# A change to a kernel

A Trainium2 kernel in Tile. Each change is traced through the code before it is run; then its result is given, and at the end why.

## The inputs

From the reference program:

~~~python
D_MODEL = 1024
BATCH = 1
SEQ = 1024
DEPTH = 2
CHUNK = 64
D_MIX = D_MODEL
GROUP_W = D_MIX // 4
NORM_EPS = 1e-6
MASK_VALUE = -1e30
GATE_FLOOR = 1e-20
A_KERNEL = 31
B_HEADS = 4
B_DK = GROUP_W // B_HEADS
B_DV = GROUP_W // B_HEADS
C_HEADS = 4
C_HEADDIM = GROUP_W // C_HEADS
C_GROUPS = 2
C_STATE = 128
C_CONV = 4
C_XBC = GROUP_W + 2 * C_GROUPS * C_STATE
D_HEADS = 4
D_Q_RANK = 256
D_KV_RANK = 128
D_NOPE = 64
D_ROPE = 32
D_VDIM = GROUP_W // D_HEADS
ROPE_THETA = 10000.0
Q_BLOCK = 128
IN_SPLITS = (GROUP_W, GROUP_W, GROUP_W,
             GROUP_W, GROUP_W, GROUP_W, GROUP_W,
             C_XBC, C_HEADS, GROUP_W,
             D_Q_RANK, D_KV_RANK, D_ROPE, GROUP_W)
N_IN = sum(IN_SPLITS)
kernel_name = 'hymba_style_streaming_hybrid_trunk'
~~~

The reference program's inputs, by name, type and shape:

~~~text
x: float32 [1, 1024, 1024]
positions: int32 [1, 1024]
pre_norm_g: float32 [2, 1024]
post_norm_g: float32 [2, 1024]
w_in: float32 [2, 1024, 3492]
w_out: float32 [2, 1024, 1024]
a_dw_w: float32 [2, 31, 256]
a_dw_b: float32 [2, 256]
a_ln_g: float32 [2, 256]
a_ln_b: float32 [2, 256]
a_pw_w: float32 [2, 256, 256]
a_pw_b: float32 [2, 256]
b_lb_logits: float32 [2, 256]
b_norm_g: float32 [2, 256]
c_conv_w: float32 [2, 4, 768]
c_conv_b: float32 [2, 768]
c_dt_bias: float32 [2, 4]
c_a_log: float32 [2, 4]
c_d: float32 [2, 4]
c_norm_g: float32 [2, 256]
d_qa_g: float32 [2, 256]
d_qb_w: float32 [2, 256, 384]
d_kva_g: float32 [2, 128]
d_kvb_w: float32 [2, 128, 512]
~~~

## The kernel

This version passes the check below. Parts that the changes do not touch are left out, as marked.

~~~python
import math
from contextlib import ExitStack
import numpy as np
import concourse.bass as bass
import concourse.tile as tile
from concourse import mybir
from concourse._compat import with_exitstack
F32 = mybir.dt.float32
F32R = mybir.dt.float32r
BF16 = mybir.dt.bfloat16
I32 = mybir.dt.int32
U8 = mybir.dt.uint8
AF = mybir.ActivationFunctionType
ALU = mybir.AluOpType
AX = mybir.AxisListType
PSUM = bass.MemoryType.PSUM
DRAM = bass.MemoryType.DRAM
NBLK = 19
NK4 = 6
NT1, NT15, NT2 = 7, 3, 4
P = 128
S = 1024
D = 1024
NT = S // P
SMA = ("psg", "ptp", "pty", "pab", "pcb", "psV", "ptA")
KD = D // P
L = 2
ND = 416
NV = 260
EPS = 1e-6
ORDER = list(range(NT))[::-1]
LN_EPS = 1e-5
SCALE = 96.0 ** -0.5
PLAN = {
    "v": (0, 21, 8), "a": (21, 62, 41), "fq": (62, 105, 41), "dt": (70, 80, 9), "conv": (45, 320, 120),
    "gb": (105, 127, 21), "b": (108, 250, 132), "ga": (127, 168, 21), "gd": (168, 209, 21), "gc": (209, 250, 21),
    "x": (250, 311, 61.5), "at": (325, 390, 17), "c": (312, 393, 48.2), "d": (314, 398, 72),
    "att": (402, 510, 144.8), "w": (400, 500, 8),
}
C_DWW, C_DWB, C_LNG, C_LNB = 0, 62, 64, 66
C_CW, C_CB = 68, 92
C_BG, C_CG, C_QAG, C_KVG = 98, 100, 102, 104
C_LB = 105
NCOL = 109
R_PWB, R_DTB, R_ALOG, R_D = 0, 256, 260, 264
NROW = 268
@with_exitstack
def trunk_kernel(ctx, tc, x, pos, pre_g, post_g, wd, wv, w256, wo, cols, rows, pw, qb, kvb,
                 ident, tri, lmask, invf, negmask, halfrow, bones, out):
    nc = tc.nc
    V, A, T, G = nc.vector, nc.scalar, nc.tensor, nc.gpsimd
    cst = ctx.enter_context(tc.tile_pool(name="cst", bufs=1))
    lay = ctx.enter_context(tc.tile_pool(name="lay", bufs=1))
    wst = ctx.enter_context(tc.tile_pool(name="wst", bufs=2))
    dram = ctx.enter_context(tc.tile_pool(name="scr", bufs=1, space=DRAM))
    pbig = ctx.enter_context(tc.tile_pool(name="pbig", bufs=2, space=PSUM))
    psm = ctx.enter_context(tc.tile_pool(name="psm", bufs=2, space=PSUM))
    def big(name):
        return pbig.tile([P, 1024], F32, tag="big", name=name)
    def sm(name):
        tag = "smA" if name in SMA else "smB"
        return psm.tile([P, 512], F32, tag=tag, name=name)
    idn = cst.tile([P, P], F32, name="idn")
    nc.sync.dma_start(out=idn, in_=ident)
    trit = cst.tile([P, P], F32, name="trit")
    nc.gpsimd.dma_start(out=trit, in_=tri)
    msk = cst.tile([P, 576], U8, name="msk")
    nc.gpsimd.dma_start(out=msk, in_=lmask)
    negb = cst.tile([P, P], BF16, name="negb")
    nc.gpsimd.dma_start(out=negb, in_=negmask)
    halfb = cst.tile([1, 192], BF16, name="halfb")
    nc.gpsimd.dma_start(out=halfb, in_=halfrow)
    ones = cst.tile([P, P], F32, name="ones")
    G.memset(ones, 1.0)
    bon = cst.tile([P, 2], F32, name="bon")
    nc.gpsimd.dma_start(out=bon, in_=bones)
    eps = cst.tile([P, 2], F32, name="eps")
    G.memset(eps[:, 0:1], EPS)
    G.memset(eps[:, 1:2], LN_EPS)
    hpi = cst.tile([P, 1], F32, name="hpi")
    G.memset(hpi, math.pi / 2)
    def rstd(out_, ms, e=0):
        A.activation(out_, ms, AF.Ln, bias=eps[:, e:e + 1])
        A.activation(out_, out_, AF.Exp, scale=-0.5)
    cosT = cst.tile([P, NT, 2, 16], F32, name="cosT")
    sinT = cst.tile([P, NT, 2, 16], F32, name="sinT")
    with tc.tile_pool(name="rot", bufs=1) as rp:
        posi = rp.tile([P, NT], I32, name="posi")
        nc.sync.dma_start(out=posi, in_=pos)
        posf = rp.tile([P, NT], F32, name="posf")
        V.tensor_copy(posf, posi)
        inv = rp.tile([P, 16], F32, name="inv")
        nc.sync.dma_start(out=inv, in_=invf.partition_broadcast(P))
        ang = rp.tile([P, NT, 16], F32, name="ang")
        V.tensor_tensor(ang, posf.unsqueeze(2).to_broadcast([P, NT, 16]),
                        inv.unsqueeze(1).to_broadcast([P, NT, 16]), op=ALU.mult)
        nn = rp.tile([P, NT, 16], F32, name="nn")
        V.tensor_scalar(nn, ang, 1.0 / (2 * math.pi), 12582912.0, op0=ALU.mult, op1=ALU.add)
        V.tensor_scalar(nn, nn, -12582912.0, None, op0=ALU.add)
        c1 = 6.28125
        c2 = float(np.float32(np.float64(2 * math.pi - c1)).view(np.uint32) & np.uint32(0xFFFFF000)) if False else 0.0019350051879882812
        c3 = float(2 * math.pi - c1 - c2)
        for c in (c1, c2, c3):
            V.scalar_tensor_tensor(ang, nn, -c, ang, op0=ALU.mult, op1=ALU.add)
        V.tensor_scalar(ang, ang, 3.1415925, -3.1415925, op0=ALU.min, op1=ALU.max)
        A.activation(sinT[:, :, 1, :], ang, AF.Sin)
        V.scalar_tensor_tensor(ang, ang, -1.0, ang, op0=ALU.mult, op1=ALU.max)
        A.activation(cosT[:, :, 0, :], ang, AF.Sin, scale=-1.0, bias=hpi)
        V.tensor_copy(cosT[:, :, 1, :], cosT[:, :, 0, :])
        V.tensor_scalar(sinT[:, :, 0, :], sinT[:, :, 1, :], -1.0, None, op0=ALU.mult)
    ysp = dram.tile([S, D], F32, name="ysp")
    xsp = dram.tile([S, D], F32, name="xsp")
    gsp = dram.tile([S, D], F32, name="gsp")
    acsp = dram.tile([NT * 4, P], F32, name="acsp")
    def split(hi, lo, src):
        A.copy(hi, src)
        V.tensor_tensor(lo, src, hi.bitcast(F32), op=ALU.subtract)
    def load_chunk(l, which, idx=0, spare=None):
        hs, ls = [], []
        if which == "d":
            parts, kk, n = 4, 2, ND
        elif which == "v":
            parts, kk, n = 2, 4, NV
        else:
            parts, kk, n = 2, 4, 256
        for q in range(parts):
            src = wd[l, q] if which == "d" else wv[l, q] if which == "v" else w256[l, idx, q]
            raw = wst.tile([P, kk, n], F32, tag="raw", name="raw")
            nc.sync.dma_start(out=raw, in_=src)
            if spare is not None and q == parts - 1:
                h = spare.tile([P, kk, n], F32R, tag="k4", name="wh4", bufs=NK4)
                lo = spare.tile([P, kk, n], F32R, tag="k4", name="wl4", bufs=NK4)
            else:
                h = wst.tile([P, kk, n], F32R, tag="wh", name="wh", bufs=3)
                lo = wst.tile([P, kk, n], F32R, tag="wl", name="wl", bufs=3)
            split(h, lo, raw)
            for k in range(kk):
                hs.append(h[:, k, :])
                ls.append(lo[:, k, :])
        return hs, ls
    def proj_tok(hT, hs, ls, i, n, ps):
        hh, hl = hT
        for k in range(KD):
            a = hh[:, k, i * P:(i + 1) * P]
            b = hl[:, k, i * P:(i + 1) * P]
            T.matmul(ps[:, :n], a, hs[k], start=(k == 0), stop=False)
            T.matmul(ps[:, :n], a, ls[k], start=False, stop=False)
            T.matmul(ps[:, :n], b, hs[k], start=False, stop=(k == KD - 1))
    def proj_feat(hT, hs, ls, m, ps):
        hh, hl = hT
        for k in range(KD):
            w = hs[k][:, m * P:(m + 1) * P]
            wl = ls[k][:, m * P:(m + 1) * P]
            for h in range(2):
                T.matmul(ps[:, h * 512:(h + 1) * 512], w, hh[:, k, h * 512:(h + 1) * 512],
                         start=(k == 0), stop=False)
            for h in range(2):
                T.matmul(ps[:, h * 512:(h + 1) * 512], w, hl[:, k, h * 512:(h + 1) * 512],
                         start=False, stop=False)
            for h in range(2):
                T.matmul(ps[:, h * 512:(h + 1) * 512], wl, hh[:, k, h * 512:(h + 1) * 512],
                         start=False, stop=(k == KD - 1))
            yield 1.28
    def pre_norm(pool, xt, gpre, hT, i):
        hh, hl = hT
        hn = pool.tile([P, D], F32, tag="hn", name="hn", bufs=2)
        ss = pool.tile([P, 1], F32, tag="ss", name="ss", bufs=4)
        A.activation(hn, xt, AF.Square, scale=1.0 / 32, accum_out=ss)
        rstd(ss, ss)
        V.scalar_tensor_tensor(hn, xt, ss, gpre, op0=ALU.mult, op1=ALU.mult)
        for g in range(2):
            ps = sm("pst")
            for k in range(4):
                T.transpose(ps[:, k * P:(k + 1) * P], hn[:, (g * 4 + k) * P:(g * 4 + k + 1) * P], idn)
            split(hh[:, g * 4:g * 4 + 4, i * P:(i + 1) * P], hl[:, g * 4:g * 4 + 4, i * P:(i + 1) * P],
                  ps.rearrange("p (k t) -> p k t", k=4))
    class Thread:
        def __init__(self, gen, start, end, total):
            self.gen, self.start, self.span, self.total = gen, start, end - start, total
            self.done = 0.0
        def pos(self):
            return self.start + self.span * self.done / self.total
    def weave(threads, until):
        while threads:
            t = min(threads, key=Thread.pos)
            if t.pos() > until:
                return
            w = next(t.gen, None)
            if w is None:
                threads.remove(t)
            else:
                t.done += w
    sides = ["left", "right"]
    hpool = tc.alloc_tile_pool(name="h0", bufs=1, side="left")
    hT = (hpool.tile([P, KD, S], F32R, name="hh0"), hpool.tile([P, KD, S], F32R, name="hl0"))
    with tc.tile_pool(name="x0", bufs=4, side="right") as xp:
        gpre = xp.tile([P, D], F32, tag="gpre", name="gpre", bufs=1)
        nc.gpsimd.dma_start(out=gpre, in_=pre_g[0].partition_broadcast(P))
        for i in range(NT):
            xt = xp.tile([P, D], F32, tag="xt", name="xt")
            (nc.sync if i % 2 == 0 else nc.scalar).dma_start(out=xt, in_=x[i * P:(i + 1) * P, :])
            pre_norm(xp, xt, gpre, hT, i)
    for l in range(L):
        my, other = sides[l % 2], sides[1 - l % 2]
        col = lay.tile([P, NCOL], F32, tag="col", name="col")
        nc.gpsimd.dma_start(out=col, in_=cols[l])
        row = lay.tile([P, NROW], F32, tag="row", name="row")
        nc.gpsimd.dma_start(out=row, in_=rows[l].partition_broadcast(P))
        br = tc.alloc_tile_pool(name=f"br{l}", bufs=1, side=other)
        pwt = br.tile([P, 2, 256], F32, tag="pwt", name="pwt")
        qbt = br.tile([P, 2, 384], F32, tag="qbt", name="qbt")
        kvt = br.tile([P, 512], F32, tag="kvt", name="kvt")
        def shaped(t, shape):
            if shape is not None and len(shape) == 3:
                t = t.rearrange("p (a b) -> p a b", a=shape[1])
            elif shape is not None and len(shape) == 4:
                t = t.rearrange("p (a b c) -> p a b c", a=shape[1], b=shape[2])
            return t
        def blk(name, n=512, shape=None, parts=P):
            return shaped(br.tile([parts, n], F32, tag="blk", name=name, bufs=NBLK, padded_shape=[P, 544]), shape)
        def k4(name, shape=None):
            return shaped(br.tile([P, S], F32, tag="k4", name=name, bufs=NK4), shape)
        def tmp(n, name, shape=None, parts=P):
            tag, cap, nb = ("t1k", 256, NT1) if n <= 256 else ("t15", 384, NT15) if n <= 384 else ("t2k", 512, NT2)
            return shaped(br.tile([parts, n], F32, tag=tag, name=name, bufs=nb, padded_shape=[P, cap]), shape)
        def small(n, name, bufs=2, shape=None):
            return shaped(br.tile([P, n], F32, tag=name, name=name, bufs=bufs), shape)
        def rows4(dt_, c, g):
            return dt_[g * 512:(g + 1) * 512, c * 256:(c + 1) * 256].rearrange("(j p) n -> p j n", p=P)
        gates = {}
        def gate(idx, c, keep=False):
            hs, ls = load_chunk(l, "w", idx)
            for g in range(2):
                gt = k4("gt", (P, 4, 256)) if keep else None
                for j in range(4):
                    ps = sm("psg")
                    proj_tok(hT, hs, ls, g * 4 + j, 256, ps)
                    if not keep and j % 2 == 0:
                        gt = tmp(512, "gt", (P, 2, 256))
                    A.copy(gt[:, j if keep else j % 2, :], ps[:, :256])
                    if not keep and j % 2 == 1:
                        A.activation(gt, gt, AF.Silu)
                        nc.gpsimd.dma_start(out=rows4(gsp, c, g)[:, j - 1:j + 1, :], in_=gt)
                    yield 2.6
                if keep:
                    A.activation(gt, gt, AF.Silu)
                    gates[c, g] = gt
                yield 0.1
        def get_gate(c, g):
            if (c, g) in gates:
                return gates[c, g]
            gt = k4("gl", (P, 4, 256))
            nc.gpsimd.dma_start(out=gt, in_=rows4(gsp, c, g))
            return gt
        def put_y(c, g, gt):
            nc.gpsimd.dma_start(out=rows4(ysp, c, g), in_=gt)
        dtr = small(32, "dtr", 1, (P, NT, 4))
        vB = []
        def th_v():
            hs, ls = load_chunk(l, "v")
            for i in range(NT):
                if i % 2 == 0:
                    vt = blk("vB", 512, (P, 2, 256))
                ps = sm("psV")
                proj_tok(hT, hs, ls, i, NV, ps)
                A.copy(vt[:, i % 2, :], ps[:, :256])
                V.tensor_copy(dtr[:, i, :], ps[:, 256:260])
                vB.append(vt[:, i % 2, :])
                yield 1
        dt, da, nacs = small(32, "dt", 1, (P, NT, 4)), small(32, "da", 1, (P, NT, 4)), small(32, "nacs", 1)
        wdec, dcy, ecs = (small(32, n_, 1, (P, NT, 4)) for n_ in ("wdec", "dcy", "ecs"))
        def th_dt():
            def bc4(ap):
                return ap.unsqueeze(1).to_broadcast([P, NT, 4])
            dta, dtb = small(32, "dta", 1, (P, NT, 4)), small(32, "dtb", 1, (P, NT, 4))
            nega = small(4, "nega", 1)
            V.tensor_tensor(dtr, dtr, bc4(row[:, R_DTB:R_DTB + 4]), op=ALU.add)
            V.scalar_tensor_tensor(dta, dtr, -1.0, dtr, op0=ALU.mult, op1=ALU.max)
            A.activation(dta, dta, AF.Exp, scale=-1.0)
            A.activation(nega, row[:, R_ALOG:R_ALOG + 4], AF.Exp)
            V.tensor_scalar(nega, nega, -1.0, None, op0=ALU.mult)
            V.tensor_scalar(dtb, dta, 2.0, None, op0=ALU.add)
            V.reciprocal(dtb, dtb)
            V.tensor_tensor(dta, dta, dtb, op=ALU.mult)
            V.tensor_tensor(dtb, dta, dta, op=ALU.mult)
            V.tensor_scalar(dt, dtb, 1.0 / 17, 1.0 / 15, op0=ALU.mult, op1=ALU.add)
            yield 1
            for n in (13, 11, 9, 7, 5, 3, 1):
                V.tensor_tensor(dt, dt, dtb, op=ALU.mult)
                V.tensor_scalar(dt, dt, 1.0 / n, None, op0=ALU.add)
                yield 1
            V.scalar_tensor_tensor(dt, dt, 2.0, dta, op0=ALU.mult, op1=ALU.mult)
            V.scalar_tensor_tensor(dt, dtr, 0.0, dt, op0=ALU.max, op1=ALU.add)
            V.tensor_tensor(da, dt, bc4(nega), op=ALU.mult)
            pcs = sm("pcs")
            daf = da.rearrange("p t h -> p (t h)")
            T.matmul(pcs[:, 0:32], trit, daf, start=True, stop=True)
            T.matmul(pcs[:, 32:64], ones, daf, start=True, stop=True)
            V.tensor_scalar(nacs, pcs[:, 0:32], -1.0, None, op0=ALU.mult)
            V.tensor_tensor(wdec.rearrange("p t h -> p (t h)"), pcs[:, 32:64], nacs, op=ALU.add)
            A.activation(wdec, wdec, AF.Exp)
            A.activation(dcy.rearrange("p t h -> p (t h)"), pcs[:, 32:64], AF.Exp)
            A.activation(ecs.rearrange("p t h -> p (t h)"), pcs[:, 0:32], AF.Exp)
            acs = small(32, "acs", 1)
            V.tensor_copy(acs, pcs[:, 0:32])
            pct = sm("pct")
            T.transpose(pct[0:32, 0:P], acs, idn)
            acT = br.tile([32, P], F32, tag="acT", name="acT")
            V.tensor_copy(acT, pct[0:32, 0:P])
            nc.gpsimd.dma_start(out=acsp, in_=acT)
            yield 1
        hpads, ca = {}, {}
        def th_a():
            nc.gpsimd.dma_start(out=pwt, in_=pw[l])
            for m in range(2):
                hs, ls = load_chunk(l, "w", 2 + m)
                ps = big("psA")
                yield from proj_feat(hT, hs, ls, 0, ps)
                sg = k4("sg")
                A.activation(sg, ps, AF.Sigmoid)
                ps = big("psA")
                yield from proj_feat(hT, hs, ls, 1, ps)
                for h in range(2):
                    hp = blk("hpad", 542)
                    if h == 0:
                        G.memset(hp[:, 0:30], 0.0)
                        V.tensor_tensor(hp[:, 30:542], ps[:, 0:512], sg[:, 0:512], op=ALU.mult)
                    else:
                        V.tensor_tensor(hp, ps[:, 482:1024], sg[:, 482:1024], op=ALU.mult)
                    hpads[m, h] = hp
        def th_conv():
            for m in range(2):
                w = [col[:, C_DWW + m * 31 + k:C_DWW + m * 31 + k + 1] for k in range(31)]
                for h in range(2):
                    hp = hpads[m, h]
                    t = blk("ca")
                    A.activation(t, hp[:, 30:542], AF.Identity, scale=w[30], bias=col[:, C_DWB + m:C_DWB + m + 1])
                    for k in range(30):
                        V.scalar_tensor_tensor(t, hp[:, k:k + 512], w[k], t, op0=ALU.mult, op1=ALU.add)
                        yield 1
                    ca[m, h] = t
        def th_atail():
            for g in range(2):
                mv = small(8, "mvA", 2, (P, 4, 2))
                pts = []
                gt = get_gate(0, g)
                for j in range(4):
                    pt = sm("ptA")
                    for m in range(2):
                        T.transpose(pt[:, m * P:(m + 1) * P], ca[m, g][:, j * P:(j + 1) * P], idn)
                    st = small(6, "stA", 2)
                    V.bn_stats(st, pt[:, 0:256])
                    V.bn_aggr(mv[:, j, :], st)
                    hn = tmp(256, "hnA")
                    A.copy(hn, pt[:, 0:256])
                    pts.append(hn)
                    yield 1
                rstd(mv[:, :, 1], mv[:, :, 1], 1)
                yield 0.5
                for j in range(4):
                    hn = pts[j]
                    V.tensor_scalar(hn, hn, mv[:, j, 0:1], mv[:, j, 1:2], op0=ALU.subtract, op1=ALU.mult)
                    pt2 = sm("pt2A")
                    hs_ = tmp(256, "hsA", (P, 2, P))
                    for m in range(2):
                        T.transpose(pt2[:, m * P:(m + 1) * P], hn[:, m * P:(m + 1) * P], idn)
                        A.activation(hs_[:, m, :], pt2[:, m * P:(m + 1) * P], AF.Silu,
                                     scale=col[:, C_LNG + m:C_LNG + m + 1], bias=col[:, C_LNB + m:C_LNB + m + 1])
                    py = sm("pyA")[:, 0:256]
                    for m in range(2):
                        T.matmul(py, hs_[:, m, :], pwt[:, m, :], start=(m == 0), stop=(m == 1))
                    V.tensor_tensor(hn, py, row[:, R_PWB:R_PWB + 256], op=ALU.add)
                    V.tensor_tensor(gt[:, j, :], hn, gt[:, j, :], op=ALU.mult)
                    yield 1
                put_y(0, g, gt)
        qp, kr_, fg = {}, {}, {}
        def th_fq():
            lbt = small(6, "lbt", 1)
            if l > 0:
                lg = col[:, C_LB:C_LB + 4]
                V.tensor_tensor(lbt[:, 0:2], lg[:, 0:2], lg[:, 2:4], op=ALU.max)
                for d in range(2):
                    V.tensor_tensor(lbt[:, 2 + 2 * d:4 + 2 * d], lg[:, 2 * d:2 * d + 2], lbt[:, 0:2], op=ALU.subtract)
                A.activation(lbt[:, 2:6], lbt[:, 2:6], AF.Exp)
                V.tensor_tensor(lbt[:, 0:2], lbt[:, 2:4], lbt[:, 4:6], op=ALU.add)
                V.reciprocal(lbt[:, 0:2], lbt[:, 0:2])
                for d in range(2):
                    V.tensor_tensor(lbt[:, 2 + 2 * d:4 + 2 * d], lbt[:, 2 + 2 * d:4 + 2 * d], lbt[:, 0:2], op=ALU.mult)
                V.tensor_tensor(lbt[:, 0:2], lbt[:, 2:4], lbt[:, 4:6], op=ALU.add)
                V.tensor_tensor(lbt[:, 0:2], lbt[:, 0:2], lbt[:, 2:4], op=ALU.subtract)
                V.tensor_scalar(lbt[:, 2:4], lbt[:, 0:2], -1.0, 1.0, op0=ALU.mult, op1=ALU.add)
            for m in range(2):
                hs, ls = load_chunk(l, "w", m)
                ps = big("psF")
                yield from proj_feat(hT, hs, ls, 0, ps)
                for h in range(2):
                    hp_ = ps[:, h * 512:(h + 1) * 512]
                    f, k_ = blk("fg"), blk("krb")
                    A.activation(f, hp_, AF.Sigmoid)
                    A.activation(k_, hp_, AF.Sigmoid, scale=-1.0)
                    if l > 0:
                        lb, om = lbt[:, m:m + 1], lbt[:, 2 + m:3 + m]
                        V.tensor_scalar(f, f, om, lb, op0=ALU.mult, op1=ALU.add)
                        V.tensor_scalar(k_, k_, om, None, op0=ALU.mult)
                    V.tensor_scalar(f, f, 1e-20, None, op0=ALU.max)
                    fg[m, h], kr_[m, h] = f, k_
                ps = big("psQ")
                yield from proj_feat(hT, hs, ls, 1, ps)
                for h in range(2):
                    qp[m, h] = blk("qp")
                    A.copy(qp[m, h], ps[:, h * 512:(h + 1) * 512])
        def th_b():
# ... lines 413 to 418 left out
            for g in range(2):
# ... lines 420 to 440 left out
                for lev in range(7):
# ... lines 442 to 446 left out
                    for m in range(2):
# ... lines 448 to 462 left out
                        V.tensor_tensor(nx, pv[:, :, 0], pv[:, :, 1], op=ALU.mult)
                        nxt.append(nx)
                        yield 2
                    for c in range(2):
                        V.copy_predicated(
                            amat[c].rearrange("p a (b o u) -> p a b o u", o=2, u=u)[:, :, :, 1, :],
                            msk[:, lev * 64:(lev + 1) * 64].rearrange("p (b u) -> p b u", u=u).unsqueeze(1).to_broadcast([P, 8, nb, u]),
                            pl[:, c * 512:(c + 1) * 512].rearrange("p (a b u) -> p a b u", a=8, u=u))
                    yield 1
                    prev = nxt
                    toff += w // 2
                for m in range(2):
                    G.tensor_tensor(qp[m, g], qz[m][:, 0, :], qz[m][:, 1, :], op=ALU.add)
                gt = get_gate(1, g)
                ms = small(16, "msB", 2)
                for t_ in range(4):
                    i = g * 4 + t_
                    csl = slice(t_ * P, (t_ + 1) * P)
                    po = sm("poB")[:, 0:256]
                    for h in range(4):
                        m, r = h // 2, h % 2
                        T.matmul(po[:, h * 64:(h + 1) * 64], amat[t_ // 2][:, (t_ % 2) * 4 + m * 2 + r, :],
                                 vB[i][:, h * 64:(h + 1) * 64], start=(h == 0), stop=False, skip_group_check=True)
                    for m in range(2):
                        T.matmul(po[:, m * P:(m + 1) * P], qp[m, g][:, csl], stB[:, m, :],
                                 start=False, stop=(m == 1), skip_group_check=True)
                    if i < NT - 1:
                        ptk = sm("ptkB")
                        for m in range(2):
                            T.transpose(ptk[:, m * P:(m + 1) * P], kr_[m, g][:, csl], idn)
                        kt = tmp(256, "ktB")
                        A.copy(kt, ptk[:, 0:256])
                        pS = sm("pSB")
                        for h in range(4):
                            r0 = (h % 2) * 64
                            T.matmul(pS[r0:r0 + 64, (h // 2) * 64:(h // 2) * 64 + 64], kt[:, h * 64:(h + 1) * 64],
                                     vB[i][:, h * 64:(h + 1) * 64], start=True, stop=True)
                        for m in range(2):
                            for r in range(2):
                                rs, cs = slice(r * 64, r * 64 + 64), slice(r * 64, r * 64 + 64)
                                V.scalar_tensor_tensor(stB[rs, m, cs], stB[rs, m, cs], prev[m][rs, t_:t_ + 1],
                                                       pS[rs, m * 64:(m + 1) * 64], op0=ALU.mult, op1=ALU.add)
                    sq = tmp(256, "sqB", (P, 4, 64))
                    A.activation(sq, po.rearrange("p (h d) -> p h d", h=4), AF.Square, scale=1.0 / 8)
                    V.tensor_reduce(ms[:, t_ * 4:t_ * 4 + 4], sq, AX.X, ALU.add)
                    V.tensor_tensor(gt[:, t_, :], po, gt[:, t_, :], op=ALU.mult)
                    yield 5
                rstd(ms, ms)
                gv = gt.rearrange("p j (h d) -> p (j h) d", h=4)
                V.tensor_tensor(gv, gv, ms.unsqueeze(2).to_broadcast([P, 16, 64]), op=ALU.mult)
                put_y(1, g, gt)
                yield 1
        xbc = []
        def th_x():
            for ch in range(3):
                hs, ls = load_chunk(l, "w", 4 + ch)
                for m in range(2):
                    b = ch * 2 + m
                    ps = big("psx")
                    yield from proj_feat(hT, hs, ls, m, ps)
                    w = [col[:, C_CW + b * 4 + k:C_CW + b * 4 + k + 1] for k in range(4)]
                    xh = []
                    for h in range(2):
                        xp_ = blk("xpad", 515)
                        if h == 0:
                            G.memset(xp_[:, 0:3], 0.0)
                            A.copy(xp_[:, 3:515], ps[:, 0:512])
                        else:
                            A.copy(xp_, ps[:, 509:1024])
                        t = blk(f"xbc{b}")
                        A.activation(t, ps[:, h * 512:(h + 1) * 512], AF.Identity, scale=w[3], bias=col[:, C_CB + b:C_CB + b + 1])
                        for k in range(3):
                            V.scalar_tensor_tensor(t, xp_[:, k:k + 512], w[k], t, op0=ALU.mult, op1=ALU.add)
                        A.activation(t, t, AF.Silu)
                        xh.append(t)
                    xbc.append(xh)
        def th_c():
            hst = small(256, "hst", 1)
            G.memset(hst, 0.0)
            for g4 in range(2):
                gt = get_gate(2, g4)
                ms = small(8, "msc", 2)
                for j in range(4):
# ... lines 546 to 596 left out
                    jk = br.tile([P, 256], BF16, tag="jk", name="jkC", bufs=1)
# ... lines 598 to 608 left out
        def th_d():
            nc.gpsimd.dma_start(out=qbt, in_=qb[l])
            nc.gpsimd.dma_start(out=kvt, in_=kvb[l])
            for kb in range(2):
                V.tensor_scalar(qbt[:, kb, :], qbt[:, kb, :], col[:, C_QAG + kb:C_QAG + kb + 1], None, op0=ALU.mult)
            V.tensor_scalar(kvt, kvt, col[:, C_KVG:C_KVG + 1], None, op0=ALU.mult)
            hs, ls = load_chunk(l, "d", spare=br)
            for i in range(NT):
                g = i // 4
                if i % 4 == 0:
                    for h in range(4):
                        kT[h, g] = blk("kT", parts=96)
                    for c in range(2):
                        cqT[c, g] = blk("cqT")
                if i % 2 == 0:
                    vt = blk("vD", 512, (P, 8, 64))
                vD[i] = vt[:, (i % 2) * 4:(i % 2) * 4 + 4, :]
                csl = slice((i % 4) * P, (i % 4 + 1) * P)
                pd_ = big("psd")
                ps, pt = pd_[:, 0:512], pd_[:, 512:1024]
                proj_tok(hT, hs, ls, i, ND, ps)
                ms = small(2, "msd", 3)
                cn = tmp(384, "cn")
                jd = br.tile([P, 384], BF16, tag="jd", name="jd", bufs=1)
                A.copy(cn, ps[:, 0:384])
                krd = small(32, "krd", 2, (P, 2, 16))
                V.tensor_copy(krd.rearrange("p a j -> p (a j)"), ps[:, 384:416])
                A.activation(jd[:, 0:256], cn[:, 0:256], AF.Square, scale=1.0 / 16, accum_out=ms[:, 0:1])
                A.activation(jd[:, 256:384], cn[:, 256:384], AF.Square, scale=128.0 ** -0.5, accum_out=ms[:, 1:2])
                rstd(ms, ms)
                V.tensor_copy(rq[:, i:i + 1], ms[:, 0:1])
                for c in range(3):
                    T.transpose(pt[:, c * P:(c + 1) * P], cn[:, c * P:(c + 1) * P], idn)
                ckT = small(P, "ckT", 2)
                V.tensor_copy(ckT, pt[:, 256:384])
                for c in range(2):
                    A.copy(cqT[c, g][:, csl], pt[:, c * P:(c + 1) * P])
                yield 6
                pk_ = big("pk")
                pk, ptk = pk_[:, 0:512], pk_[:, 512:1024]
                T.matmul(pk, ckT, kvt, start=True, stop=True)
                pkv = pk.rearrange("p (h d) -> p h d", h=4)
                kk = tmp(384, "kk", (P, 4, 96))
                A.mul(kk[:, :, 0:64], pkv[:, :, 0:64], ms[:, 1:2])
                A.mul(vD[i], pkv[:, :, 64:128], ms[:, 1:2])
                k1, k2 = small(32, "kr1", 2, (P, 2, 16)), small(32, "kr2", 2, (P, 2, 16))
                V.tensor_tensor(k1, krd, cosT[:, i], op=ALU.mult)
                for a in range(2):
                    V.tensor_tensor(k2[:, a, :], krd[:, 1 - a, :], sinT[:, i, a, :], op=ALU.mult)
                V.tensor_tensor(k1, k1, k2, op=ALU.add)
                V.tensor_copy(kk[:, :, 64:96],
                              k1.rearrange("p a j -> p (a j)").unsqueeze(1).to_broadcast([P, 4, 32]))
                for h in range(4):
                    T.transpose(ptk[0:96, h * P:(h + 1) * P], kk[:, h, :], idn)
                for h in range(4):
                    (V.tensor_copy if h % 2 else A.copy)(kT[h, g][:, csl], ptk[0:96, h * P:(h + 1) * P])
                yield 3
        qTs = {}
        def th_q():
            for i in ORDER:
# ... lines 669 to 685 left out
                qTt = br.tile([96, 4, P], F32, tag="qTt", name="qTt", bufs=2)
# ... lines 687 to 689 left out
        def th_att():
            q_steps = th_q()
            next(q_steps)
            for i in ORDER:
# ... lines 694 to 727 left out
                V.tensor_tensor(yv, po.rearrange("p (h d) -> p h d", h=4),
                                sume.unsqueeze(2).to_broadcast([P, 4, 64]), op=ALU.mult)
                V.tensor_tensor(y, y, gt, op=ALU.mult)
                nc.gpsimd.dma_start(out=ysp[i * P:(i + 1) * P, 768:1024], in_=y)
                yield 0.1
        wo_t = {}
        def th_w():
            wh, wl = wo_t["h"], wo_t["l"]
            for k in range(KD):
                raw = wst.tile([P, D], F32, tag="raw", padded_shape=[P, 1040], name="rawo")
                nc.sync.dma_start(out=raw, in_=wo[l, k * P:(k + 1) * P, :])
                if k in (2, 3, 4, 5):
                    gc = col[:, C_BG + k - 2:C_BG + k - 1]
                    A.activation(wh[:, k, :], raw, AF.Copy, scale=gc)
                    V.scalar_tensor_tensor(wl[:, k, :], raw, gc, wh[:, k, :].bitcast(F32), op0=ALU.mult, op1=ALU.subtract)
                else:
                    split(wh[:, k, :], wl[:, k, :], raw)
                yield 1
        ths = [Thread(g, *w) for g, w in (
            (th_v(), PLAN["v"]), (th_a(), PLAN["a"]), (th_fq(), PLAN["fq"]), (th_dt(), PLAN["dt"]),
            (th_conv(), PLAN["conv"]), (gate(7, 1), PLAN["gb"]), (th_b(), PLAN["b"]),
            (gate(8, 0), PLAN["ga"]), (gate(9, 3), PLAN["gd"]), (gate(10, 2), PLAN["gc"]),
            (th_x(), PLAN["x"]), (th_atail(), PLAN["at"]), (th_c(), PLAN["c"]), (th_d(), PLAN["d"]))]
        weave(ths, PLAN["d"][1] + 0.5)
        hpool.release()
        wpool = tc.alloc_tile_pool(name=f"wo{l}", bufs=1, side=my)
        wo_t["h"] = wpool.tile([P, KD, D], F32R, name=f"woh{l}")
        wo_t["l"] = wpool.tile([P, KD, D], F32R, name=f"wol{l}")
        ths += [Thread(th_att(), *PLAN["att"]), Thread(th_w(), *PLAN["w"])]
        weave(ths, 1e9)
        ys, zs = {}, {}
        def out_a(i, pool):
            yt = pool()
            nc.sync.dma_start(out=yt, in_=ysp[i * P:(i + 1) * P, :])
            yh = wst.tile([P, KD, P], F32R, tag="wh", padded_shape=[P, KD, 130], name="yh", bufs=3)
            yl = wst.tile([P, KD, P], F32R, tag="wl", padded_shape=[P, KD, 130], name="yl", bufs=3)
            for g in range(2):
                pt = sm("pty")
                for k in range(4):
                    T.transpose(pt[:, k * P:(k + 1) * P], yt[:, (g * 4 + k) * P:(g * 4 + k + 1) * P], idn)
                split(yh[:, g * 4:g * 4 + 4, :], yl[:, g * 4:g * 4 + 4, :], pt.rearrange("p (k t) -> p k t", k=4))
            ys[i] = yh, yl
        def out_b(i):
            yh, yl = ys[i]
            wh, wl = wo_t["h"], wo_t["l"]
            pz = big("pz")
            for k in range(KD):
                for a, w in ((yh, wh), (yh, wl), (yl, wh)):
                    for n in range(2):
                        T.matmul(pz[:, n * 512:(n + 1) * 512], a[:, k, :], w[:, k, n * 512:(n + 1) * 512],
                                 start=(k == 0 and a is yh and w is wh), stop=(k == KD - 1 and a is yl))
            zs[i] = pz
# ... lines 780 to 783 left out
        if l + 1 < L:
            hpool = tc.alloc_tile_pool(name=f"h{l + 1}", bufs=1, side=other)
            hTn = (hpool.tile([P, KD, S], F32R, name=f"hh{l + 1}"), hpool.tile([P, KD, S], F32R, name=f"hl{l + 1}"))
        else:
            hpool, hTn = None, None
        op = tc.alloc_tile_pool(name=f"op{l}", bufs=1, side=my)
        gpost = op.tile([P, D], F32, tag="gpost", name="gpost")
        nc.gpsimd.dma_start(out=gpost, in_=post_g[l].partition_broadcast(P))
        if l + 1 < L:
            gpre = op.tile([P, D], F32, tag="gpre", name="gpre")
            nc.gpsimd.dma_start(out=gpre, in_=pre_g[l + 1].partition_broadcast(P))
        def out_c(i):
            pz = zs[i]
            tsl = slice(i * P, (i + 1) * P)
            xt = op.tile([P, D], F32, tag="xt", name="xt", bufs=2)
            nc.gpsimd.dma_start(out=xt, in_=(x if l == 0 else xsp)[tsl, :])
            zt = op.tile([P, D], F32, tag="zt", name="zt", bufs=1)
            ss = op.tile([P, 1], F32, tag="ss", name="ssz", bufs=4)
            A.activation(zt, pz, AF.Square, scale=1.0 / 32, accum_out=ss)
            rstd(ss, ss)
            V.scalar_tensor_tensor(zt, pz, ss, gpost, op0=ALU.mult, op1=ALU.mult)
            V.tensor_tensor(xt, xt, zt, op=ALU.add)
            if l + 1 < L:
                nc.gpsimd.dma_start(out=xsp[tsl, :], in_=xt)
                pre_norm(op, xt, gpre, hTn, i)
            else:
                nc.sync.dma_start(out=out[tsl, :], in_=xt)
        for n, i in enumerate(ORDER):
            if n > 0:
                out_b(i)
            if n + 2 < NT:
                out_a(ORDER[n + 2], lambda: op.tile([P, D], F32, tag="yt", name="yt", bufs=2))
            out_c(i)
        op.release()
        wpool.release()
        hT = hTn
def pin_tables(nc):
    both = {AF.Exp, AF.Ln}
    plain = {AF.Copy, AF.Identity, AF.Square}
    end = nc.cur_bb.bb.instructions
    for f in nc.m.functions:
        for b in f.blocks:
            cur, k = None, 0
            while k < len(b.instructions):
                i = b.instructions[k]
                fn = getattr(i, "func", None) if type(i).__name__ == "InstActivation" else None
                if fn is not None and fn not in plain:
                    if fn in both and cur != "both":
                        nc.scalar.preload_act_table_set("natural_log_exp_and_others")
# ... lines 833 to 836 left out
def prepare(inputs):
# ... lines 838 to 848 left out
    w256 = np.stack([np.concatenate([w_in[:, :, s:s + P], w_in[:, :, t:t + P]], axis=2)
                     .reshape(L, 2, 4, P, 256).transpose(0, 1, 3, 2, 4) for s, t in pairs], axis=1)
    def blk(v):
        return v.reshape(L, -1, P).transpose(0, 2, 1)
    cols = np.zeros((L, P, NCOL), np.float32)
# ... lines 854 to 866 left out
    rows = np.concatenate([a["a_pw_b"], a["c_dt_bias"], a["c_a_log"], a["c_d"]], axis=1)
# ... lines 868 to 879 left out
    invf = (np.float32(10000.0) ** (-np.arange(0, 32, 2, dtype=np.float32) / np.float32(32))).astype(np.float32)
# ... lines 881 to 891 left out
def kernel(**inputs):
# ... lines 893 to 896 left out
    for name, v in prepare(inputs).items():
        v = np.ascontiguousarray(v)
        arrays[f"in_{name}_dram"] = v
        args.append(nc.dram_tensor(f"in_{name}_dram", v.shape, mybir.dt.from_np(v.dtype), kind="ExternalInput").ap())
    args.append(nc.dram_tensor("out_0_dram", (S, D), F32, kind="ExternalOutput").ap())
# ... lines 902 to 906 left out
TCKW = dict(schedule_with_timeline_sim=True)
~~~

## The check

Each version is built for the chip and then run in the instruction-level simulator with its race detector on. The run must end, and the outputs must be finite and agree with the reference within bounds. A version can fail by a data race, a semaphore race, a deadlock, NaN or inf, wrong values, a read of memory that it has not written, or a refusal by the build. The simulator fills memory that was never written with NaN and refuses most reads of bytes that still belong to an earlier tile. Tile gives a tile its slot at its first write; tiles of one tag take their slots in the order in which the code first writes them, while other ready work may be reordered; a deadlock over slots is found when the kernel is built.

## Change 1, to the kernel above

~~~diff
--- before.py
+++ after.py
@@ -22,7 +22,7 @@
 S = 1024
 D = 1024
 NT = S // P
-SMA = ("psg", "ptp", "pty", "pab", "pcb", "psV", "ptA")
+SMA = ("psg", "ptp", "pty", "psV", "ptA", "pt2A", "pyA")
 KD = D // P
 L = 2
 ND = 416
@@ -33,9 +33,9 @@
 SCALE = 96.0 ** -0.5
 PLAN = {
     "v": (0, 21, 8), "a": (21, 62, 41), "fq": (62, 105, 41), "dt": (70, 80, 9), "conv": (45, 320, 120),
-    "gb": (105, 127, 21), "b": (108, 250, 132), "ga": (127, 168, 21), "gd": (168, 209, 21), "gc": (209, 250, 21),
-    "x": (250, 311, 61.5), "at": (325, 390, 17), "c": (312, 393, 48.2), "d": (314, 398, 72),
-    "att": (402, 510, 144.8), "w": (400, 500, 8),
+    "gb": (105, 127, 21), "b": (108, 250, 120), "ga": (127, 168, 21), "gc": (168, 209, 21), "gd": (311, 330, 21),
+    "x": (250, 311, 61.5), "at": (325, 390, 22), "c": (312, 393, 48.2), "d": (318, 400, 72),
+    "rot": (300, 301, 1), "att": (402, 510, 144.8), "w": (400, 500, 8),
 }
 C_DWW, C_DWB, C_LNG, C_LNB = 0, 62, 64, 66
 C_CW, C_CB = 68, 92
@@ -61,7 +61,7 @@
         tag = "smA" if name in SMA else "smB"
         return psm.tile([P, 512], F32, tag=tag, name=name)
     idn = cst.tile([P, P], F32, name="idn")
-    nc.sync.dma_start(out=idn, in_=ident)
+    nc.gpsimd.dma_start(out=idn, in_=ident)
     trit = cst.tile([P, P], F32, name="trit")
     nc.gpsimd.dma_start(out=trit, in_=tri)
     msk = cst.tile([P, 576], U8, name="msk")
@@ -84,30 +84,6 @@
         A.activation(out_, out_, AF.Exp, scale=-0.5)
     cosT = cst.tile([P, NT, 2, 16], F32, name="cosT")
     sinT = cst.tile([P, NT, 2, 16], F32, name="sinT")
-    with tc.tile_pool(name="rot", bufs=1) as rp:
-        posi = rp.tile([P, NT], I32, name="posi")
-        nc.sync.dma_start(out=posi, in_=pos)
-        posf = rp.tile([P, NT], F32, name="posf")
-        V.tensor_copy(posf, posi)
-        inv = rp.tile([P, 16], F32, name="inv")
-        nc.sync.dma_start(out=inv, in_=invf.partition_broadcast(P))
-        ang = rp.tile([P, NT, 16], F32, name="ang")
-        V.tensor_tensor(ang, posf.unsqueeze(2).to_broadcast([P, NT, 16]),
-                        inv.unsqueeze(1).to_broadcast([P, NT, 16]), op=ALU.mult)
-        nn = rp.tile([P, NT, 16], F32, name="nn")
-        V.tensor_scalar(nn, ang, 1.0 / (2 * math.pi), 12582912.0, op0=ALU.mult, op1=ALU.add)
-        V.tensor_scalar(nn, nn, -12582912.0, None, op0=ALU.add)
-        c1 = 6.28125
-        c2 = float(np.float32(np.float64(2 * math.pi - c1)).view(np.uint32) & np.uint32(0xFFFFF000)) if False else 0.0019350051879882812
-        c3 = float(2 * math.pi - c1 - c2)
-        for c in (c1, c2, c3):
-            V.scalar_tensor_tensor(ang, nn, -c, ang, op0=ALU.mult, op1=ALU.add)
-        V.tensor_scalar(ang, ang, 3.1415925, -3.1415925, op0=ALU.min, op1=ALU.max)
-        A.activation(sinT[:, :, 1, :], ang, AF.Sin)
-        V.scalar_tensor_tensor(ang, ang, -1.0, ang, op0=ALU.mult, op1=ALU.max)
-        A.activation(cosT[:, :, 0, :], ang, AF.Sin, scale=-1.0, bias=hpi)
-        V.tensor_copy(cosT[:, :, 1, :], cosT[:, :, 0, :])
-        V.tensor_scalar(sinT[:, :, 0, :], sinT[:, :, 1, :], -1.0, None, op0=ALU.mult)
     ysp = dram.tile([S, D], F32, name="ysp")
     xsp = dram.tile([S, D], F32, name="xsp")
     gsp = dram.tile([S, D], F32, name="gsp")
@@ -161,10 +137,9 @@
                 T.matmul(ps[:, h * 512:(h + 1) * 512], wl, hh[:, k, h * 512:(h + 1) * 512],
                          start=False, stop=(k == KD - 1))
             yield 1.28
-    def pre_norm(pool, xt, gpre, hT, i):
+    def pre_norm(hn, xt, gpre, hT, i):
         hh, hl = hT
-        hn = pool.tile([P, D], F32, tag="hn", name="hn", bufs=2)
-        ss = pool.tile([P, 1], F32, tag="ss", name="ss", bufs=4)
+        ss = lay.tile([P, 1], F32, tag="ss", name="ss", bufs=4)
         A.activation(hn, xt, AF.Square, scale=1.0 / 32, accum_out=ss)
         rstd(ss, ss)
         V.scalar_tensor_tensor(hn, xt, ss, gpre, op0=ALU.mult, op1=ALU.mult)
@@ -193,19 +168,10 @@
     sides = ["left", "right"]
     hpool = tc.alloc_tile_pool(name="h0", bufs=1, side="left")
     hT = (hpool.tile([P, KD, S], F32R, name="hh0"), hpool.tile([P, KD, S], F32R, name="hl0"))
-    with tc.tile_pool(name="x0", bufs=4, side="right") as xp:
-        gpre = xp.tile([P, D], F32, tag="gpre", name="gpre", bufs=1)
-        nc.gpsimd.dma_start(out=gpre, in_=pre_g[0].partition_broadcast(P))
-        for i in range(NT):
-            xt = xp.tile([P, D], F32, tag="xt", name="xt")
-            (nc.sync if i % 2 == 0 else nc.scalar).dma_start(out=xt, in_=x[i * P:(i + 1) * P, :])
-            pre_norm(xp, xt, gpre, hT, i)
     for l in range(L):
         my, other = sides[l % 2], sides[1 - l % 2]
         col = lay.tile([P, NCOL], F32, tag="col", name="col")
-        nc.gpsimd.dma_start(out=col, in_=cols[l])
         row = lay.tile([P, NROW], F32, tag="row", name="row")
-        nc.gpsimd.dma_start(out=row, in_=rows[l].partition_broadcast(P))
         br = tc.alloc_tile_pool(name=f"br{l}", bufs=1, side=other)
         pwt = br.tile([P, 2, 256], F32, tag="pwt", name="pwt")
         qbt = br.tile([P, 2, 384], F32, tag="qbt", name="qbt")
@@ -255,17 +221,33 @@
         def put_y(c, g, gt):
             nc.gpsimd.dma_start(out=rows4(ysp, c, g), in_=gt)
         dtr = small(32, "dtr", 1, (P, NT, 4))
-        vB = []
+        vB = {}
         def th_v():
+            xts = []
+            def load_x(i):
+                if i < NT:
+                    xts.append(k4("xt"))
+                    (nc.sync if i % 2 == 0 else nc.scalar).dma_start(out=xts[i], in_=x[i * P:(i + 1) * P, :])
+            if l == 0:
+                load_x(0)
+                gpre = k4("gpre")
+                nc.scalar.dma_start(out=gpre, in_=pre_g[0].partition_broadcast(P))
+                load_x(1)
+                load_x(2)
             hs, ls = load_chunk(l, "v")
-            for i in range(NT):
-                if i % 2 == 0:
-                    vt = blk("vB", 512, (P, 2, 256))
+            nc.gpsimd.dma_start(out=row, in_=rows[l].partition_broadcast(P))
+            nc.gpsimd.dma_start(out=col, in_=cols[l])
+            for i in ORDER if l > 0 else range(NT):
+                if l == 0:
+                    load_x(i + 3)
+                    pre_norm(k4("hn"), xts[i], gpre, hT, i)
+                if i // 2 not in vB:
+                    vB[i // 2] = blk("vB", 512, (P, 2, 256))
+                vt = vB[i // 2]
                 ps = sm("psV")
                 proj_tok(hT, hs, ls, i, NV, ps)
                 A.copy(vt[:, i % 2, :], ps[:, :256])
                 V.tensor_copy(dtr[:, i, :], ps[:, 256:260])
-                vB.append(vt[:, i % 2, :])
                 yield 1
         dt, da, nacs = small(32, "dt", 1, (P, NT, 4)), small(32, "da", 1, (P, NT, 4)), small(32, "nacs", 1)
         wdec, dcy, ecs = (small(32, n_, 1, (P, NT, 4)) for n_ in ("wdec", "dcy", "ecs"))
@@ -342,8 +324,7 @@
         def th_atail():
             for g in range(2):
                 mv = small(8, "mvA", 2, (P, 4, 2))
-                pts = []
-                gt = get_gate(0, g)
+                hn = k4("hnA", (P, 4, 256))
                 for j in range(4):
                     pt = sm("ptA")
                     for m in range(2):
@@ -351,28 +332,52 @@
                     st = small(6, "stA", 2)
                     V.bn_stats(st, pt[:, 0:256])
                     V.bn_aggr(mv[:, j, :], st)
-                    hn = tmp(256, "hnA")
-                    A.copy(hn, pt[:, 0:256])
-                    pts.append(hn)
+                    A.copy(hn[:, j, :], pt[:, 0:256])
                     yield 1
                 rstd(mv[:, :, 1], mv[:, :, 1], 1)
-                yield 0.5
                 for j in range(4):
-                    hn = pts[j]
-                    V.tensor_scalar(hn, hn, mv[:, j, 0:1], mv[:, j, 1:2], op0=ALU.subtract, op1=ALU.mult)
+                    V.tensor_scalar(hn[:, j, :], hn[:, j, :], mv[:, j, 0:1], mv[:, j, 1:2], op0=ALU.subtract, op1=ALU.mult)
+                yield 1
+                hs_ = k4("hsA", (P, 2, 512))
+                for m in range(2):
                     pt2 = sm("pt2A")
-                    hs_ = tmp(256, "hsA", (P, 2, P))
-                    for m in range(2):
-                        T.transpose(pt2[:, m * P:(m + 1) * P], hn[:, m * P:(m + 1) * P], idn)
-                        A.activation(hs_[:, m, :], pt2[:, m * P:(m + 1) * P], AF.Silu,
-                                     scale=col[:, C_LNG + m:C_LNG + m + 1], bias=col[:, C_LNB + m:C_LNB + m + 1])
+                    for j in range(4):
+                        T.transpose(pt2[:, j * P:(j + 1) * P], hn[:, j, m * P:(m + 1) * P], idn)
+                    A.activation(hs_[:, m, :], pt2, AF.Silu,
+                                 scale=col[:, C_LNG + m:C_LNG + m + 1], bias=col[:, C_LNB + m:C_LNB + m + 1])
+                    yield 1
+                gt = get_gate(0, g)
+                for j in range(4):
                     py = sm("pyA")[:, 0:256]
                     for m in range(2):
-                        T.matmul(py, hs_[:, m, :], pwt[:, m, :], start=(m == 0), stop=(m == 1))
-                    V.tensor_tensor(hn, py, row[:, R_PWB:R_PWB + 256], op=ALU.add)
-                    V.tensor_tensor(gt[:, j, :], hn, gt[:, j, :], op=ALU.mult)
+                        T.matmul(py, hs_[:, m, j * P:(j + 1) * P], pwt[:, m, :], start=(m == 0), stop=(m == 1))
+                    V.tensor_tensor(hn[:, j, :], py, row[:, R_PWB:R_PWB + 256], op=ALU.add)
+                    V.tensor_tensor(gt[:, j, :], hn[:, j, :], gt[:, j, :], op=ALU.mult)
                     yield 1
                 put_y(0, g, gt)
+        def th_rot():
+            posi = br.tile([P, NT], I32, tag="posi", name="posi")
+            nc.gpsimd.dma_start(out=posi, in_=pos)
+            posf = small(NT, "posf", 1)
+            V.tensor_copy(posf, posi)
+            inv = small(16, "inv", 1)
+            nc.gpsimd.dma_start(out=inv, in_=invf.partition_broadcast(P))
+            ang = tmp(128, "ang", (P, NT, 16))
+            V.tensor_tensor(ang, posf.unsqueeze(2).to_broadcast([P, NT, 16]),
+                            inv.unsqueeze(1).to_broadcast([P, NT, 16]), op=ALU.mult)
+            nn = tmp(128, "nn", (P, NT, 16))
+            V.tensor_scalar(nn, ang, 1.0 / (2 * math.pi), 12582912.0, op0=ALU.mult, op1=ALU.add)
+            V.tensor_scalar(nn, nn, -12582912.0, None, op0=ALU.add)
+            c1, c2 = 6.28125, 0.0019350051879882812
+            for c in (c1, c2, 2 * math.pi - c1 - c2):
+                V.scalar_tensor_tensor(ang, nn, -c, ang, op0=ALU.mult, op1=ALU.add)
+            V.tensor_scalar(ang, ang, 3.1415925, -3.1415925, op0=ALU.min, op1=ALU.max)
+            V.scalar_tensor_tensor(nn, ang, -1.0, ang, op0=ALU.mult, op1=ALU.max)
+            A.activation(sinT[:, :, 1, :], ang, AF.Sin)
+            A.activation(cosT[:, :, 0, :], nn, AF.Sin, scale=-1.0, bias=hpi)
+            V.tensor_copy(cosT[:, :, 1, :], cosT[:, :, 0, :])
+            V.tensor_scalar(sinT[:, :, 0, :], sinT[:, :, 1, :], -1.0, None, op0=ALU.mult)
+            yield 1
         qp, kr_, fg = {}, {}, {}
         def th_fq():
             lbt = small(6, "lbt", 1)
@@ -482,7 +487,7 @@
                     for h in range(4):
                         m, r = h // 2, h % 2
                         T.matmul(po[:, h * 64:(h + 1) * 64], amat[t_ // 2][:, (t_ % 2) * 4 + m * 2 + r, :],
-                                 vB[i][:, h * 64:(h + 1) * 64], start=(h == 0), stop=False, skip_group_check=True)
+                                 vB[i // 2][:, i % 2, h * 64:(h + 1) * 64], start=(h == 0), stop=False, skip_group_check=True)
                     for m in range(2):
                         T.matmul(po[:, m * P:(m + 1) * P], qp[m, g][:, csl], stB[:, m, :],
                                  start=False, stop=(m == 1), skip_group_check=True)
@@ -496,7 +501,7 @@
                         for h in range(4):
                             r0 = (h % 2) * 64
                             T.matmul(pS[r0:r0 + 64, (h // 2) * 64:(h // 2) * 64 + 64], kt[:, h * 64:(h + 1) * 64],
-                                     vB[i][:, h * 64:(h + 1) * 64], start=True, stop=True)
+                                     vB[i // 2][:, i % 2, h * 64:(h + 1) * 64], start=True, stop=True)
                         for m in range(2):
                             for r in range(2):
                                 rs, cs = slice(r * 64, r * 64 + 64), slice(r * 64, r * 64 + 64)
@@ -747,7 +752,7 @@
             (th_v(), PLAN["v"]), (th_a(), PLAN["a"]), (th_fq(), PLAN["fq"]), (th_dt(), PLAN["dt"]),
             (th_conv(), PLAN["conv"]), (gate(7, 1), PLAN["gb"]), (th_b(), PLAN["b"]),
             (gate(8, 0), PLAN["ga"]), (gate(9, 3), PLAN["gd"]), (gate(10, 2), PLAN["gc"]),
-            (th_x(), PLAN["x"]), (th_atail(), PLAN["at"]), (th_c(), PLAN["c"]), (th_d(), PLAN["d"]))]
+            (th_x(), PLAN["x"]), *([(th_rot(), PLAN["rot"])] if l == 0 else []), (th_atail(), PLAN["at"]), (th_c(), PLAN["c"]), (th_d(), PLAN["d"]))]
         weave(ths, PLAN["d"][1] + 0.5)
         hpool.release()
         wpool = tc.alloc_tile_pool(name=f"wo{l}", bufs=1, side=my)
@@ -805,7 +810,8 @@
             V.tensor_tensor(xt, xt, zt, op=ALU.add)
             if l + 1 < L:
                 nc.gpsimd.dma_start(out=xsp[tsl, :], in_=xt)
-                pre_norm(op, xt, gpre, hTn, i)
+                hn = op.tile([P, D], F32, tag="hn", name="hn", bufs=2)
+                pre_norm(hn, xt, gpre, hTn, i)
             else:
                 nc.sync.dma_start(out=out[tsl, :], in_=xt)
         for n, i in enumerate(ORDER):
~~~

### Trace

1. Hunks in order.
 - `SMA`: "pt2A" and "pyA" move to tag smA; "ptp", "pab" and "pcb" move to smB.
 - `PLAN`: b total 120, gc earlier, gd at 311–330, at total 22, d at 318–400, new rot.
 - `idn` load moves to the gpsimd queue; the rotary block leaves the preamble and becomes `th_rot` (t1k and small tags).
 - `pre_norm` takes `hn`; `ss` goes to pool `lay`. The x0 pool goes, and layer 0 pre-norm runs in `th_v` on k4.
 - `row`/`col` loads move into `th_v`; `vB` becomes a dict keyed `i // 2`; layer 1 walks `ORDER`.
 - `th_atail` uses three k4 tiles; `th_b` indexes `vB[i // 2][:, i % 2, ...]`; `out_c` makes its own `hn`.

2. PSUM tags: big 2×2 banks, smA 2, smB 2, eight in all, unchanged. "pab", "pcb" and "ptp" have no printed use; th_c, th_att and th_b are partly left out, so their smB pressure cannot be settled here.

3. Do the plan totals match the yields? `th_atail` yields 4+1+2+4 = 11 per g, 22 in all. A gate yields 8×2.6+0.2 = 21. For b the visible yields per g are 7×5+20+1 = 56; the rest is left out. If its true sum were 132, b would end near 264 and overlap x. A total only shifts where code is emitted, and about one x block (four blk tiles) would fall beside b's last tiles.

4. `th_v`, layer 0: do six k4 slots suffice? First writes run xt0, gpre, xt1, xt2, xt3, hn0: six. Trip i=1: xt4 takes the slot that xt0 frees after `V.scalar_tensor_tensor(hn, xt, ss, gpre, ...)`; hn1 takes hn0's after the transposes. Middle trip i=4: gpre, xt4..xt7, hn4: six. Trips 5 to 7 load nothing more. gpre stays live, and slots come from a free pool, so no rotation lands on it. `xts[i]` is appended in index order. th_v's last next falls at 21, tied with th_a but listed first, so `sg` comes after.

5. Who writes hT, row and col before their reads? `pre_norm` at i writes columns of token block i, and `proj_tok` at i reads just that block. th_a, th_fq and the gates start at 21 or later. The row and col DMAs are in th_v's first step at position 0; first readers are th_conv (45) and th_dt (70). In layer 1 the single slots wait for layer 0's readers.

6. `vB`: layer 1 visits 7, 6, ..., so `vB[3]` is made at i=7 and filled at i=6; both halves are written before th_b at 108. For i=5, `vB[2][:, 1, h*64:...]` is the tile and half that th_v wrote. `dtr[:, i, :]` covers all i.

7. `th_rot`: `tmp(128, ...)` viewed `(P, 8, 16)` matches. `nn` becomes max(-ang, ang), then sin(pi/2 - nn) gives cosine; `sinT[:, :, 1, :]` reads ang itself, which is no longer overwritten. c3 is the same expression. Emission at 300 precedes d at 318, and cosT lives in `cst` for layer 1. The table preload for the Exp or Ln that follows Sin rests on pin_tables, partly left out.

8. `th_atail` values: `hn[:, j, m*P:(m+1)*P]` transposed fills columns j of `pt2`, features by tokens; four 128-column transposes are 512 fp32, one 2 KiB bank, agreeing with the Trainium skill's PSUM page. The Silu's scale and bias per feature m agree. `hs_[:, m, j*P:...]` is the lhsT for token block j. The 11th yield precedes `put_y`, and every `gt[:, j, :]` is already written.

9. Are gates read after being written? gc ends at 209, before th_c (312). gd ends at 330, before th_att (402). ga ends at 168, before at. hT is released after 400.5; d ends at exactly 400.

10. Suspicion: gd and d together want too many `wh` slots (`bufs=3`). gd holds two wh and two wl until its last `proj_tok`. d's load at 318 wants three more plus two k4 tiles. d's first part takes the third slot; its parts 1 and 2 wait on gd. raw has two slots, so raw3 waits for raw1's split, which waits for gd. Hence wh4 and wl4 are not written until gd ends, and at's `hn`, later in k4 order, waits too. Does gd wait on at? Both use smA.

11. Positions: gd's projections fall at 311, 313.35, 315.71, 318.06, 320.50, 322.85, 325.21, 327.56. at's ptA falls at 325 and 327.95. So smA order is six psg, ptA0, psg7, psg8, ptA1. ptA0 holds one slot, stuck on `A.copy(hn[:, j, :], pt[:, 0:256])`. The other slot serves psg7, is freed by its copy into a t2k tile, then serves psg8. gd therefore ends, wh frees, d's parts land, wh4/wl4 are written, and hn follows. Had ptA1 come before psg8, a cycle would exist; the margin is 0.4 of a position. Layer 1 has the same positions.

12. k4 at the tail: wh4, wl4, c's `gl`, hn, hs_ and at's gl make six of six. c's second gl (near 352.5) falls between at's gl (345.7) and the next hn (357.5); even if c lags, it takes a slot freed when at's g=0 ends. Any further k4 in th_c is left out.

13. blk: after the conv, ca 4, xbc 12 and cqT 2 are 18 of 19, so one slot is left for vt, and four kT must wait. at frees two ca after g=0's `ptA` loop and two in g=1's, which need only hn and smA; g=0 uses the slots of step 12. So at advances without d's big tiles, and kT follows.

14. Space: br gains posi, posf and inv, about 128 bytes, and lay four `ss`; pools x0 and rot vanish. The total has left-out parts and the growth is small. `out_c` keeps hn in op with two buffers, as the old pre_norm did there.

15. Weighing: no printed line breaks values or initialisation. The riskiest new access is hn in `th_atail`, behind wh4 in k4 order and sharing smA with gd; the order psg8 before ptA1 closes it. What remains is the left-out th_c with its PSUM tag change, where a deadlock would be the fault. The forecast is that the version passes.

Verdict before the run: it passes the check (chance of passing: 70 in 100).

### Result

The version passed the check.

## Why change 1 passed

A near version deadlocked:

~~~text
DeadlockException: Deadlock detected!
Tile xt_142 (needed by I-143, InstDMACopy from kernel.py::232) is waiting for a slot of tag 'k4' of pool 'br0' (bufs=6); all of that tag's slots are held by gpre_118, xt_119, xt_122, xt_136, xt_138, xt_140.
Tile row_5887 (needed by I-5914, InstDMACopy from kernel.py::239) is waiting for a slot of tag 'row' (without tag= or offset=, a tile's tag is its name) of pool 'lay' (bufs=1); all of that tag's slots are held by row_103.
Tile col_5886 (needed by I-5915, InstDMACopy from kernel.py::240) is waiting for a slot of tag 'col' (without tag= or offset=, a tile's tag is its name) of pool 'lay' (bufs=1); all of that tag's slots are held by col_102.
[cut]
~~~

From that version to this one (the hunks that bear on the fault; 4 others are left out):

~~~diff
--- before.py
+++ after.py
@@ -222,31 +222,31 @@
             nc.gpsimd.dma_start(out=rows4(ysp, c, g), in_=gt)
         dtr = small(32, "dtr", 1, (P, NT, 4))
-        vB = []
+        vB = {}
         def th_v():
-            vorder = ORDER if l > 0 else list(range(NT))
-            if l == 0:
-                gpre = k4("gpre")
-                xts = []
-                for i in range(NT):
+            xts = []
+            def load_x(i):
+                if i < NT:
                     xts.append(k4("xt"))
                     (nc.sync if i % 2 == 0 else nc.scalar).dma_start(out=xts[i], in_=x[i * P:(i + 1) * P, :])
-                    if i == 0:
-                        nc.scalar.dma_start(out=gpre, in_=pre_g[0].partition_broadcast(P))
-                    if i == 1:
-                        hs, ls = load_chunk(l, "v")
-            else:
-                hs, ls = load_chunk(l, "v")
+            if l == 0:
+                load_x(0)
+                gpre = k4("gpre")
+                nc.scalar.dma_start(out=gpre, in_=pre_g[0].partition_broadcast(P))
+                load_x(1)
+                load_x(2)
+            hs, ls = load_chunk(l, "v")
             nc.gpsimd.dma_start(out=row, in_=rows[l].partition_broadcast(P))
             nc.gpsimd.dma_start(out=col, in_=cols[l])
-            for i in range(NT):
+            for i in ORDER if l > 0 else range(NT):
                 if l == 0:
+                    load_x(i + 3)
                     pre_norm(k4("hn"), xts[i], gpre, hT, i)
-                if i % 2 == 0:
-                    vt = blk("vB", 512, (P, 2, 256))
+                if i // 2 not in vB:
+                    vB[i // 2] = blk("vB", 512, (P, 2, 256))
+                vt = vB[i // 2]
                 ps = sm("psV")
                 proj_tok(hT, hs, ls, i, NV, ps)
                 A.copy(vt[:, i % 2, :], ps[:, :256])
                 V.tensor_copy(dtr[:, i, :], ps[:, 256:260])
-                vB.append(vt[:, i % 2, :])
                 yield 1
         dt, da, nacs = small(32, "dt", 1, (P, NT, 4)), small(32, "da", 1, (P, NT, 4)), small(32, "nacs", 1)
~~~

The change could most easily have broken in `th_v` of layer 0, where `gpre`, the `xt` tiles and the `hn` tiles share tag "k4" with six slots.

The near version wrote all eight `xt` tiles before any `hn`. Its message lists the six holders: `gpre_118` and five `xt` tiles. The sixth, `xt_142`, waits for a slot. An `xt` slot is freed only after `pre_norm` has read it, and `pre_norm` first writes `hn`, which stands behind the remaining `xt` tiles of the same tag. So nothing can free a slot. `row_5887` and `col_5886` are likely downstream: layer 1's loads wait for layer 0's `row_103` and `col_102`, whose readers lie behind the block.

The passing version loads three tiles ahead and puts `load_x(i + 3)` directly before `pre_norm(k4("hn"), xts[i], gpre, hT, i)`. The first six writes are `xt` 0, `gpre`, `xt` 1 to 3 and the first `hn`. `xt` 4 then takes a slot already free or about to be. At most `gpre`, four `xt` and one `hn` are needed together.

The deciding rule, that tiles of one tag are first written in code order, comes from the stated check; the message shows the held slots. The four other hunks between the two versions are not printed; the message names the `k4` block first, and the separate effect of those hunks is not run.

On a chip. No chip run of this version is shown, and a pass in the simulator leaves that open.

The trace in hindsight. Step 4 decided it: it counted the six k4 slots and ran trips 0, 1 and 4, closing the same tag that blocked the near version. Step 1 is false on one name: it says that `ptp` moves to smB, but the new `SMA` still lists `ptp`, so only `pab` and `pcb` move, and the smA order of step 11 leaves out any unprinted use of `ptp`. That slip does not touch the `k4` count. Step 15 names `hn` in `th_atail` as the riskiest access; the near message points to `th_v` instead, which step 4 had already closed. The pass settles the doubts of steps 2, 3, 11, 12 and 13 for this build; the cycle that step 11 describes for `ptA1` before `psg8` is not run. Steps 2, 3, 7 and 12 rested partly on left-out lines of th_b, th_c, th_att and pin_tables.

To carry over. When loads and the scratch tile that consumes them are put on one slot tag, list the first writes in code order and check that the scratch tile gets a slot before the prefetched tiles fill all `bufs`.
